# A change to a kernel

A Trainium2 kernel in raw Bass. Each change is traced through the code before it is run; then its result is given, and at the end why.

## The inputs

From the reference program:

~~~python
D_MODEL = 1024
BATCH = 1
SEQ = 256
DEPTH = 2
CTX_LEN = 256
GRID_W = 64
CONV_DIM = 512
CONV_K = 31
NA_HEADS = 8
HEAD_DIM = 64
NA_DIM = NA_HEADS * HEAD_DIM
NA_KH_MAX = 8
NA_KW = 16
ROPE_THETA = 10000.0
FFN_DIM = 2816
FFN_CONV_K = 3
N_BRANCH = 2
EPS = 1e-6
GLU_END = 2 * CONV_DIM
QKV_END = GLU_END + 3 * NA_DIM
IN_DIM = QKV_END + N_BRANCH * D_MODEL
N_MIXERS = 2
SB_HEADS = 16
SB_HEAD_DIM = D_MODEL // SB_HEADS
Q_BLOCK = 128
D_RNN = (D_MODEL * 5) // 4
LRU_BLOCKS = 10
LRU_BLOCK_W = D_RNN // LRU_BLOCKS
CONV_W = 4
LRU_C = 8.0
D_FF = ((8 * D_MODEL // 3 + 127) // 128) * 128
N_SUB = 3
MACARON_W = 0.5
N_SB_LAYERS = (DEPTH + 1) // 2
N_LRU_LAYERS = DEPTH // 2
_drawn_inputs = setup_inputs
def setup_inputs(seed=0):
    out = dict(first_inputs(seed))
    for name, value in second_inputs(seed + 1).items():
        if name != "x":
            out[name + "_2"] = value
    return out
def setup_inputs(seed=0):
    import zlib
    import numpy as np
    out = dict(_drawn_inputs(seed))
    spreads = {}
    factors = {'norm1_g': 8.0,
     'conv_dw_b': 6.096,
     'conv_ln_g': 8.0,
     'conv_ln_b': 8.0,
     'na_rpb': 8.0,
     'norm2_g': 5.443,
     'ffn_dw_b': 4.849,
     'lru_b_r_2': 7.524,
     'lru_b_i_2': 3.331,
     'final_norm_g_2': 2.803}
    for name, (base, spread) in spreads.items():
        noise = np.random.default_rng([zlib.crc32(name.encode()), seed]).standard_normal(out[name].shape)
        drawn = base * np.exp(spread * noise) if base else spread * noise
        out[name] = jnp.asarray(drawn.astype(out[name].dtype))
    for name, factor in factors.items():
        out[name] = (out[name] * factor).astype(out[name].dtype)
    return out
~~~

## The kernel

This version passes the check below. Parts that the changes do not touch are left out, as marked.

~~~python
from contextlib import ExitStack
from dataclasses import dataclass
import numpy as np
import concourse.bass as bass
from concourse import mybir
P = 128
D = 1024
T = 256
DC = D // P
GRID_W = 64
CONV_C, CONV_K = 4, 31
PAD = CONV_K // 2
UW = T + 2 * PAD + 2
HD = 64
NA_H, NA_C = 8, 4
SB_H = 16
FC = 22
FA = 12
RC = 10
LRU_SLAB = (3, 2)
LRU_PARTS = (range(0, 6), range(6, RC))
SLAB = 16 * P
# ... lines 23 to 26 left out
HALF = SLAB // 2
EPS = 1e-6
N_MOD_A, N_MOD_B = 6 * D // 256, 9 * D // 256
N_MOD = 2 * N_MOD_A + 2 * N_MOD_B
N_FIRST = 8
N_DOUBLE = N_MOD_A + 9
# ... lines 33 to 40 left out
def param_columns():
    at, n = {}, 0
# ... lines 43 to 50 left out
        at[name] = (n, k)
        n += k
    return at, n
PCOL, NPARAM = param_columns()
TCOL = {"ident": (0, 128), "ones": (128, 128), "ntri": (256, 128), "nones": (384, 128), "cos": (512, 256),
# ... lines 56 to 75 left out
def build(nc, a):
    plan = []
    def stage(kind, src, width, bodies, **kw):
        src = src if isinstance(src, tuple) else (src, src)
        width = width if isinstance(width, tuple) else (width, width)
        plan.append(("slabs", Stage(kind, src, width, bodies, **kw)))
# ... lines 82 to 97 stand in the diff
        norm(x, "a", l, 3, l * N_MOD_A + 20)
        stage("upa", a[f"w_up{l}"], SLAB, FC // 2, mods=l, arg=dict(l=l))
        for part in range(2):
            stage("down", a[f"w_down{l}{part}"], (FA, FC - FA)[part] * P, 4, kc=(FA, FC - FA)[part], mods=int(early),
                  arg=dict(x=x, kind="a", l=l, v=5, need=(l + 1) * N_MOD_A, part=part))
    def ffn_b(l, f, sub, mods=1):
# ... lines 104 to 136 left out
    of_kind, seen, before, n_h, n_bias, had_x = {}, {}, None, 0, 0, False
# ... lines 138 to 184 left out
    first = next(s for what, s in plan if what == "slabs")
    with ExitStack() as ctx:
        def sb(name, shape, dt=F32):
            return ctx.enter_context(nc.sbuf_tensor(name, shape, dt))
        def sem(name):
            return ctx.enter_context(nc.semaphore(name))
# ... lines 191 to 193 left out
        res = {"x": sb("x_res", [P, DC, T]), "ctx": sb("ctx_res", [P, DC, T])}
        h_hi = sb("h_hi", [P, DC, T], F32R)
        h_lo = sb("h_lo", [P, DC, T], F32R)
        e_at = -(-nc.sbuf_base // 32) * 32
        e_both = sb("e_both", [P, 2, FC, T], F32R)
        e_hi, e_lo = e_both[:, 0], e_both[:, 1]
# ... lines 200 to 205 stand in the diff
        cols = sb("cols", [P, 4, 8])
        small = sb("small", [P, 8, RC])
        arena = sb("arena", [P, 11392])
        bias = sb("bias", [P, 2, 2, 256])
        idle = sb("idle", [P, T], F32R)
# ... lines 211 to 219 left out
        dst = {"q": view(0, NA_C, T), "k": view(1024, NA_C, T), "kc": view(3072, NA_C, T),
# ... lines 221 to 233 left out
        nsq = view(0, DC, T)
# ... lines 235 to 237 left out
        l_i, l_t = e_plain[:, 0, RC:2 * RC, :], e_plain[:, 1, RC:2 * RC, :]
        assert free0 + 4096 <= 11392 and 3 * RC * T <= 11392 and 6144 + 2304 <= 11392
# ... lines 240 to 248 stand in the diff
            return par[:, at:at + n]
        def pview(name, k):
            at, n = PCOL[name]
            return par[:, at:at + n].rearrange("p (c k) -> p c k", k=k)
        def table(name):
            at, n = TCOL[name]
            return tab[:, at:at + n]
        raw_in = [[sem(f"raw_in{p}{f}") for f in range(2)] for p in range(2)]
        hi_ready, lo_ready = sem("hi_ready"), sem("lo_ready")
        half_done = sem("half_done")
# ... lines 259 to 265 stand in the diff
        updated = sem("updated")
        sq_ready, sq_added, sum_ready, log_ready, std_ready = (
            sem(k) for k in ("sq_ready", "sq_added", "sum_ready", "log_ready", "std_ready"))
        norm_ready, hn_hi, hn_lo = sem("norm_ready"), sem("hn_hi"), sem("hn_lo")
        norm_out = sem("norm_out")
        glu_sig, glu_mul = sem("glu_sig"), sem("glu_mul")
        q_copied, r_copied, q_roped, v_copied = (sem(k) for k in ("q_copied", "r_copied", "q_roped", "v_copied"))
        conv_tap = sem("conv_tap")
        ln_sum, ln_centred, ln_sq, ln_var, ln_ms, ln_std = (sem(f"ln_{k}") for k in
                                                            ("sum", "centred", "sq", "var", "ms", "std"))
        ln_scaled, ln_hi, ln_lo = sem("ln_scaled"), sem("ln_hi"), sem("ln_lo")
        bias_in = [sem("bias_in0"), sem("bias_in1")]
        att_s, att_max, att_exp, att_diag = sem("att_s"), sem("att_max"), sem("att_exp"), sem("att_diag")
        att_t, att_tc, att_o, att_hi, att_lo = (sem(f"att_{k}") for k in ("t", "tc", "o", "hi", "lo"))
        gate_copied = sem("gate_copied")
        gm_sig, gm_mul, gm_sum, gm_hi, gm_lo = (sem(f"gm_{k}") for k in ("sig", "mul", "sum", "hi", "lo"))
        up_lin, up_tap, up_silu, up_mul, up_hi, up_lo = (sem(f"up_{k}") for k in
                                                         ("lin", "tap", "silu", "mul", "hi", "lo"))
        upb_silu, upb_mul, upb_hi, upb_lo = (sem(f"upb_{k}") for k in ("silu", "mul", "hi", "lo"))
        st_z, st_ln, st_sp, st_r, st_v, st_w, st_o, st_hi, st_lo = (
            sem(f"st_{k}") for k in ("z", "ln", "sp", "r", "v", "w", "o", "hi", "lo"))
        lin_lin, lin_tap, lin_hi, lin_lo = (sem(f"lin_{k}") for k in ("lin", "tap", "hi", "lo"))
        lru_gates, lru_exp, lru_sq, lru_root, lru_y, lru_hi, lru_lo = (
            sem(f"lru_{k}") for k in ("gates", "exp", "sq", "root", "y", "hi", "lo"))
        stored, idle_set = sem("stored"), sem("idle_set")
# ... lines 291 to 316 left out
        def gate_chunks(b, p):
            at = sum(LRU_SLAB) * b + sum(LRU_SLAB[:p])
            return range(at, at + LRU_SLAB[p])
        def gate_sum(p, f, k):
            tile = (pb[0], ps_t)[f] if p == 0 else pb[1]
            return tile[:, k // 2 if p == 0 else f, T * (k % 2):T * (k % 2 + 1)]
        def wait_up(eng, s, value):
            if not isinstance(value, int) or value > 0:
# ... lines 325 to 331 stand in the diff
                    sp.dma_start(cact[:, 0, :], a["vectors"][:, 0:D]).then_inc(vec_in[0], 16)
                if k == 1:
                    sp.dma_start(res["ctx"][:], a["ctx"]).then_inc(setup_in[2], 16)
                if k == 3:
                    sp.dma_start(tab[:], a["tables"]).then_inc(setup_in[1], 16)
                    sp.dma_start(par[:], a["params"]).then_inc(setup_in[0], 16)
            def load(s, b, p):
                g, w = s.g0 + 2 * b + p, s.width[p] // 2
                j = b if s.kind == "lgate" else 2 * b + p
                for f in range(2):
# ... lines 342 to 352 stand in the diff
                    sp.wait_ge(att_max, NA_H * n_attn)
                    sp.dma_start(masks, a["masks"]).then_inc(masks_in, 16)
                if what != "slabs":
                    continue
                def body(b, is_first, last, s=s):
                    for p in range(2):
                        if not (s is first and is_first):
                            load(s, b, p)
                sweep(sp, s, body)
            for f in range(2):
                sp.wait_ge(norm_out, DC + 4 * (f + 1))
                sp.dma_start(a["y"][:, 4 * f:4 * f + 4, :], nsq[:, 4 * f:4 * f + 4, :]).then_inc(stored, 16)
# ... lines 365 to 385 stand in the diff
            def link(ins):
                chain[0] += 1
                ins.then_inc(act_chain, 1)
                act.wait_ge(act_chain, chain[0])
            def split_hi(nx, f):
                if nx is None:
                    return
                s, b, p = nx
                g, w = s.g0 + 2 * b + p, s.width[p] // 2
                act.wait_ge(raw_in[p][f], 16 * (s.g0 // 2) + 16 + 16 * b)
# ... lines 396 to 410 stand in the diff
                    act.wait_ge(eps_set, 1)
                    act.wait_ge(setup_in[2], 16)
                if n["first_x"]:
                    act.wait_ge(setup_in[3], 16)
                if not n["fused"]:
# ... lines 416 to 421 stand in the diff
                    act.wait_ge(vec_in[2], 16)
                    nc.scalar.activation(cact[:, 1, :], cact[:, 1, :], ACT.Silu).then_inc(c_ready, 1)
                if not n["fused"]:
                    act.preload_act_table_set("natural_log_exp_and_others")
                act.wait_ge(sum_ready, i + 1)
                nc.scalar.activation(nrm[:, 2, :], ps_t[:, 0, 0:T], ACT.Ln, bias=small[:, 0, 0:1], scale=1.0 / D)\
# ... lines 428 to 444 stand in the diff
                        nc.scalar.activation(scr[:, p, 0, :], pb[p][:, 1, 0:T], ACT.Sigmoid).then_inc(glu_sig, 1)
                sweep(act, s, body)
            def do_q(s):
                r = s.arg
                def body(b, is_first, last):
# ... lines 450 to 455 stand in the diff
                            wait_up(act, q_roped, e - 1)
                            o = scr[:, p, :, :]
                        else:
                            o = dst[r["dst"]][:, j:j + 2, :]
                        nc.scalar.activation(o, pb[p][:, :, 0:T], ACT.Copy, scale=r["scale"])\
                            .then_inc(r_copied if r["rope"] else q_copied, 1)
                sweep(act, s, body)
            def do_v(s):
                def body(b, is_first, last):
# ... lines 465 to 470 stand in the diff
                            .then_inc(v_copied, 1)
# ... lines 472 to 474 left out
            def do_gate(s):
# ... lines 476 to 483 left out
                for h in range(NA_H + 2):
                    if h < NA_H:
# ... lines 486 to 488 left out
                        for t in range(2):
                            ins = nc.scalar.activation(att_p[:, h % 2, t, 0:keys], att_p[:, h % 2, t, 0:keys], ACT.Exp,
                                                       bias=small[:, 4 + h % 2, t:t + 1],
                                                       accum_out=small[:, 6 + h % 2, t:t + 1])
                        ins.then_inc(att_exp, 1)
                    if 1 <= h <= NA_H:
# ... lines 495 to 499 left out
                        nc.scalar.activation(
                            att_pt[:, k % 2, 0:nk, :].rearrange("p k (t q) -> p t k q", t=2),
                            ps_t[:, :, 0:keys].rearrange("p t (k q) -> p t k q", q=P), ACT.Copy).then_inc(att_tc, 1)
                        act.wait_ge(half_done, 2 * (s.g0 + j) + 2)
                        nc.scalar.activation(gates[:, :, j, :], pb[j % 2][:, 0, :].rearrange("p (c t) -> p c t", c=2),
                                             ACT.Copy).then_inc(gate_copied, 1)
                    if h >= 2:
# ... lines 507 to 509 left out
                        nc.scalar.activation(e_hi[r:r + HD, CONV_C + k // 2, :], ps_o[r:r + HD, k % 2, 0:T],
                                             ACT.Copy).then_inc(att_hi, 1)
# ... lines 512 to 516 left out
                    if h == LN_AT + 1:
                        act.wait_ge(ln_ms, i + 1)
                        link(nc.scalar.activation(ln_r[:, 2, :], ln_r[:, 0, :], ACT.Ln))
                        nc.scalar.activation(ln_r[:, 1, :], ln_r[:, 2, :], ACT.Exp, scale=-0.5).then_inc(ln_std, 1)
                for k in range(CONV_C):
                    act.wait_ge(ln_scaled, CONV_C * i + k + 1)
                    link(nc.scalar.activation(ln_y[:, k, :], cy[:, k, :], ACT.Silu, bias=pcol(f"ln_b{l}", k),
                                              scale=pcol(f"ln_g{l}", k)))
                    nc.scalar.activation(e_hi[:, k, :], ln_y[:, k, :], ACT.Copy).then_inc(ln_hi, 1)
                for f in range(4):
                    nc.scalar.activation(gates[:, :, 2 * f:2 * f + 2, :], gates[:, :, 2 * f:2 * f + 2, :],
                                         ACT.Sigmoid).then_inc(gm_sig, 1)
# ... lines 529 to 534 stand in the diff
                            act.wait_ge(gm_sum, 2 * s.e0 + k + 1)
                            nc.scalar.activation(e_hi[:, 8 + k, :], scr2[:, 0, f, :], ACT.Copy).then_inc(gm_hi, 1)
                sweep(act, s, body)
            def do_residual(s):
                x = res[s.arg["x"]]
                n = 2 if s.kind == "out" else 1
                def squares(j):
                    for q in range(n):
                        k = n * j + q
                        act.wait_ge(updated, s.x0 + k + 1)
# ... lines 545 to 550 stand in the diff
                            split_hi(following(s, b, p, last), 1)
                            squares(2 * b + p)
                        else:
                            prepare(split_hi, s, b, p, last)
# ... lines 555 to 558 left out
            def do_upa(s):
                l = s.arg["l"]
                taps, fb = pview(f"ffn_w{l}", 3), pview(f"ffn_b{l}", 1)
                def step(b, p, last, has_tail):
# ... lines 563 to 565 left out
                    if has_tail:
                        act.wait_ge(up_tap, 4 * e)
                        nc.scalar.activation(scr[:, 1 - p, 1, :], scr[:, 1 - p, 1, :], ACT.Silu).then_inc(up_silu, 1)
# ... lines 569 to 572 left out
                    nc.scalar.activation(scr[:, p, 1, :], pb[p][:, 1, 0:T], ACT.Identity,
                                         bias=fb[:, FC + j, :], scale=taps[:, FC + j, 1:2]).then_inc(up_lin, 1)
                    if has_tail:
                        act.wait_ge(up_mul, e)
                        nc.scalar.activation(e_hi[:, j - 1, :], scr[:, 1 - p, 0, :], ACT.Copy).then_inc(up_hi, 1)
# ... lines 578 to 669 left out
            def do_lru(n):
                early = LRU_PARTS[0].stop + 1
# ... lines 672 to 686 left out
        def _(dve):
            chain = [0]
            def link(ins):
                chain[0] += 1
                ins.then_inc(dve_chain, 1)
                dve.wait_ge(dve_chain, chain[0])
            def split_lo(nx, f):
                if nx is None:
                    return
                s, b, p = nx
                g, w = s.g0 + 2 * b + p, s.width[p] // 2
                at = slice(HALF * f, HALF * f + w)
# ... lines 699 to 720 stand in the diff
                if s.mods == 1:
# ... lines 722 to 742 stand in the diff
            link(nc.vector.reciprocal(u_, v_))
            link(nc.vector.tensor_tensor(u_, u_, e_, ALU.mult))
# ... lines 745 to 751 left out
            link(nc.vector.tensor_tensor(p_, p_, u_, ALU.add))
# ... lines 753 to 766 stand in the diff
            def newton_rsqrt(ms, rough, t, r):
                link(nc.vector.tensor_tensor(t, ms, rough, ALU.mult))
                link(nc.vector.scalar_tensor_tensor(out=t, in0=t, scalar=-0.5, in1=rough, op0=ALU.mult, op1=ALU.mult))
                link(nc.vector.scalar_tensor_tensor(out=r, in0=t, scalar=1.5, in1=rough, op0=ALU.add, op1=ALU.mult))
            def norm_columns(n):
                kind, l, v = n["kind"], n["l"], n["v"]
                if kind in ("a", "b"):
                    wait_up(dve, hn_hi, DC * n["ih"])
                    mod_vector(n, v, 1, 0.0)
                    mod_vector(n, v + 1, 0, 1.0)
                    gain = {("a", 0): pcol(f"norm1{l}", 0, 8), ("a", 3): pcol(f"norm2{l}", 0, 8)}[(kind, v)] \
                        if kind == "a" else pcol(f"norm_b{l}", 8 * (v // 3), 8)
# ... lines 779 to 785 stand in the diff
                wait_up(dve, updated, n["x0"])
                link(nc.vector.scalar_tensor_tensor(out=t, in0=total, scalar=D * EPS, in1=rough, op0=ALU.add,
                                                    op1=ALU.mult))
# ... lines 789 to 794 stand in the diff
                        nc.vector.scalar_tensor_tensor(out=o, in0=x[:, k, :], scalar=pcol(f"final_{kind[1]}", k),
                                                       in1=nrm[:, 3, :], op0=ALU.mult, op1=ALU.mult)\
                            .then_inc(norm_out, 1)
                    if n["before"] is not None:
                        split_lo(late(n), 0)
                    return
                for k in range(DC):
# ... lines 802 to 804 left out
                for k in range(DC):
                    dve.wait_ge(hn_hi, DC * n["ih"] + k + 1)
# ... lines 807 to 812 stand in the diff
                pad_edges()
                def body(b, is_first, last):
                    for p in range(2):
                        j = 2 * b + p
                        prepare(split_lo, s, b, p, last)
# ... lines 818 to 823 left out
            def conv_piece(l, k0, i):
# ... lines 825 to 829 left out
                for n in range(n0, n1):
                    t, j = n // CONV_C, n % CONV_C
                    o, u = cy[:, j, :], u_pad[:, j, t:t + T]
                    if t == 0:
                        ins = nc.vector.tensor_scalar(o, u, w[:, j, 0:1], pcol(f"conv_b{l}", j), ALU.mult, ALU.add)
                    else:
                        dve.wait_ge(conv_tap, base + n - CONV_C + 1)
                        ins = nc.vector.scalar_tensor_tensor(out=o, in0=u, scalar=w[:, j, t:t + 1], in1=o,
# ... lines 838 to 868 left out
            def do_gate(s):
# ... lines 870 to 872 left out
                for h in range(NA_H + 2):
                    if h < NA_H:
                        dve.wait_ge(att_s, a0 + h + 1)
                        wait_up(dve, att_t, a0 + h - 1)
                        for t in range(2):
# ... lines 878 to 882 left out
                            ins = nc.vector.tensor_copy(att_p[:, h % 2, t, keys - 256:keys],
# ... lines 884 to 1129 left out
            def lru_scan(f):
                part = LRU_PARTS[f]
                at = slice(part.start, part.stop)
                dve.wait_ge(lru_root, f + 1)
                link(nc.vector.tensor_tensor(l_i[:, at, :], l_i[:, at, :], l_t[:, at, :], ALU.mult))
                for j in part:
                    ins = nc.vector.tensor_tensor_scan(l_x[:, j, :], l_r[:, j, :], l_i[:, j, :], 0.0,
# ... lines 1137 to 1159 left out
            def do_lru(n):
                early = LRU_PARTS[0].stop + 1
# ... lines 1162 to 1175 left out
        def _(pe):
            ones = table("ones")
            pe.wait_ge(setup_in[1], 16)
            pe.wait_ge(idle_set, 1)
            def mm3(out, l, r, start, stop):
# ... lines 1181 to 1186 stand in the diff
            def freed(s, b, p):
                j = 2 * b + p
                return {"glu": lambda: (glu_mul, s.e0 + j + 1), "q": lambda: (q_copied, s.e0 + j + 1),
                        "qr": lambda: (r_copied, s.e0 + j + 1), "v": lambda: (v_copied, s.e0 + j + 1),
                        "gate": lambda: (gate_copied, s.e0 + j + 1), "merge": lambda: (gm_mul, 2 * (s.e0 + j + 1)),
# ... lines 1192 to 1194 left out
            def chunks(s, b, p, f):
# ... lines 1196 to 1198 left out
                if s.kind == "out":
                    at = 8 if s.arg["kind"] == "a" else 0
                    return [(e_hi[:, at + k, :], e_lo[:, at + k, :]) for k in range(DC)]
                if s.kind == "down":
                    at, n = FA if part == 1 else 0, s.kc // 2
# ... lines 1204 to 1236 left out
            def half(s, b, p, f, is_first):
                g = s.g0 + 2 * b + p
                pe.wait_ge(lo_ready, 2 * g + f + 1)
                if s.kind == "v":
                    for k in range(4 * f, 4 * f + 4):
                        for t in range(2):
                            x = [h[:, k, t * P:(t + 1) * P] for h in (h_hi, h_lo)]
                            w = [v[:, p, 256 * k:256 * (k + 1)] for v in (w_hi, w_lo)]
                            ins = mm3(pb[p][:, t, 0:256], x, w, k == 0, k == DC - 1)
                else:
                    xs = chunks(s, b, p, f)
                    n, one = len(xs), s.kind == "down"
                    for k, x in enumerate(xs):
# ... lines 1250 to 1266 left out
                        ins = mm3(o, (w_hi[:, p, c:c + P], w_lo[:, p, c:c + P]), x, start, stop)
                ins.then_inc(half_done, 1)
            def slab_after_norm(s):
                ih = s.after["ih"]
                pe.wait_ge(lo_ready, 2 * s.g0 + 2)
                for k in range(DC):
                    pe.wait_ge(hn_hi, DC * ih + k + 1)
# ... lines 1274 to 1277 left out
                for k in range(DC):
                    pe.wait_ge(hn_lo, DC * ih + k + 1)
                    for f in range(2):
                        c = HALF * f + P * k
                        ins = nc.tensor.matmul(pb[0][:, f, 0:T], w_hi[:, 0, c:c + P], h_lo[:, k, :], start=False,
                                               stop=k == DC - 1)
                        if k == DC - 1:
                            ins.then_inc(half_done, 1)
# ... lines 1286 to 1291 stand in the diff
                            slab_after_norm(s)
                        else:
                            for f in range(2):
# ... lines 1295 to 1300 stand in the diff
                    sum_squares(n["i"], DC - 2, False, False)
                    ins = sum_squares(n["i"], DC - 1, False, True)
                else:
# ... lines 1304 to 1309 stand in the diff
            def do_gate(s):
                n_ = s.arg
                i, is_ctx, a0 = n_["i"], n_["ctx"], NA_H * n_["i"]
# ... lines 1313 to 1317 left out
                for h in range(NA_H + 2):
                    j, k1, k2 = h - 1, h - 1, h - 2
                    slab = 1 <= h <= NA_H
                    if h < NA_H:
                        wait_up(pe, att_max, a0 + h)
                        c, r = h // 2, HD * (h % 2)
                        for t in range(2):
                            q = dst["q"][r:r + HD, c, t * P:(t + 1) * P]
                            keys = [dst["kc"]] if is_ctx else [dst["k"], dst["kc"]]
                            for n_k, k_ in enumerate(keys):
                                ins = nc.tensor.matmul(pb[t][:, 1, T * n_k:T * (n_k + 1)], q, k_[r:r + HD, c, :],
                                                       start=True, stop=True)
                        ins.then_inc(att_s, 1)
                    if slab:
# ... lines 1332 to 1335 left out
                        for t in range(2):
                            for q in range(nk):
                                ins = nc.tensor.matmul(ps_t[:, t, q * P:(q + 1) * P],
# ... lines 1339 to 1341 left out
                    if h == LN_AT:
                        pe.wait_ge(conv_tap, CONV_C * CONV_K * (i + 1))
                        for k in range(CONV_C):
                            ins = nc.tensor.matmul(ps_o[:, 0, T:2 * T], ones, cy[:, k, :], start=k == 0,
                                                   stop=k == CONV_C - 1)
                        ins.then_inc(ln_sum, 1)
                    if h == LN_AT + 1:
                        for k in range(CONV_C):
                            pe.wait_ge(ln_sq, 2 * i + k // 2 + 1)
                            ins = nc.tensor.matmul(ps_o[:, 1, T:2 * T], ones, ln_y[:, k, :], start=k == 0,
# ... lines 1352 to 1355 left out
                    if h >= 2:
# ... lines 1357 to 1359 left out
                        for q in range(nk):
                            v = (dst["vc"] if is_ctx else dst["v"])[:, q, HD * k2:HD * (k2 + 1)] if q < 2 else \
                                dst["vc"][:, q - 2, HD * k2:HD * (k2 + 1)]
                            ins = nc.tensor.matmul(ps_o[r:r + HD, k2 % 2, 0:T], v, att_pt[:, k2 % 2, q, :],
# ... lines 1364 to 1417 left out
def _rows(v):
    return v.reshape(-1, P).T
# ... lines 1420 to 1423 left out
def _tables():
    t = np.zeros((P, NTAB), np.float32)
    def put(name, v):
        at, n = TCOL[name]
# ... lines 1428 to 1455 left out
def arrays_of(i):
    a = {"x": _fmajor(i["x"][0]), "ctx": _fmajor(i["ctx"][0])}
    par = np.zeros((P, NPARAM), np.float32)
    def put(name, v):
        at, n = PCOL[name]
        par[:, at:at + n] = v
    mod, bias = [], []
    for l in range(2):
# ... lines 1464 to 1490 left out
            a[f"w_dn{l}{f}1"] = _pack(i["ffn_w_down_2"][l, f][FA * P:], range(8), 1)
# ... lines 1492 to 1499 stand in the diff
    a["w_sbv"] = _pack_wide(qkv[:, 2048:])
    a["w_sbo"] = _pack(i["sb_w_o_2"][0], range(8), 2)
    a["w_lin"] = _pack(i["lru_w_in_2"][0], _pairs(RC, RC), 2)
    lg = np.stack([i["lru_w_r_2"][0], i["lru_w_i_2"][0]]).reshape(2, -1, sum(LRU_SLAB), P, P)
    for p, at in enumerate((slice(0, LRU_SLAB[0]), slice(LRU_SLAB[0], None))):
# ... lines 1505 to 1527 left out
~~~

## The check

Each version is built for the chip and then run in the instruction-level simulator with its race detector on. The run must end, and the outputs must be finite and agree with the reference within bounds. A version can fail by a data race, a semaphore race, a deadlock, NaN or inf, wrong values, a read of memory that it has not written, or a refusal by the build. The simulator fills memory that was never written with NaN and refuses most reads of bytes that still belong to an earlier tile. The race detector takes semaphore waits and drains, with what follows from them, as order. Queue order serves between TensorE's matmuls and transposes, except in the row-tile case below; on another engine it does not order a compute instruction's write after an earlier compute instruction's read, whatever the distance. It also counts as data races, when nothing orders them, two engines on one PSUM bank and 32-partition quadrant, reads included; two matmuls from different row tiles of one tiling mode into one bank and quadrant; and two Pool instructions in which different Q7 cores both read or both write the same 16 partitions, the cores being counted from each operand's start partition. A wait on an engine's compute instruction covers its earlier compute instructions. Most reads of SBUF or PSUM bytes last written under another tensor's name are refused, padding included.

## Change 1, to the kernel above

~~~diff
--- before.py
+++ after.py
@@ -82,16 +82,15 @@
     def norm(x, kind, l, v, need, dest="h"):
         plan.append(("norm", dict(x=x, kind=kind, l=l, v=v, need=need, dest=dest)))
     def layer_a(l, x):
-        dbl = l == 0 and x == "ctx"
         norm(x, "a", l, 0, l * N_MOD_A + 8)
         early = l == 0 and x == "ctx"
-        stage("glu", a[f"w_glu{l}"], SLAB, 2, mods=1)
+        stage("glu", a[f"w_glu{l}"], SLAB, 2, mods=1 + early)
         rope = x == "x"
         qk = "qr" if rope else "q"
-        stage(qk, a[f"w_q{l}"], SLAB, 1, mods=int(l == 0), arg=dict(dst="q", rope=rope, scale=HD ** -0.5, conv=(l, 0, 2)))
-        stage(qk, a[f"w_k{l}"], SLAB, 1, mods=int(early), arg=dict(dst="k" if rope else "kc", rope=rope, scale=1.0, conv=(l, 2, 4)))
+        stage(qk, a[f"w_q{l}"], SLAB, 1, mods=2 if early else int(l == 0), arg=dict(dst="q", rope=rope, scale=HD ** -0.5, conv=(l, 0, 2)))
+        stage(qk, a[f"w_k{l}"], SLAB, 1, mods=2 * early, arg=dict(dst="k" if rope else "kc", rope=rope, scale=1.0, conv=(l, 2, 4)))
         stage("v", a[f"w_v{l}"], SLAB, 1, mods=int(early), arg=dict(dst="v" if rope else "vc", conv=(l, 4, 6), heads=NA_H))
-        stage("gate", a[f"w_gate{l}"], SLAB, 4, mods=int(l == 0), arg=dict(l=l, ctx=x == "ctx"))
+        stage("gate", a[f"w_gate{l}"], SLAB, 4, mods=int(l == 0 and not early), arg=dict(l=l, ctx=x == "ctx"))
         stage("merge", a[f"w_merge{l}"], SLAB, 2, mods=1 + (l == 0))
         stage("out", a[f"w_out{l}"], SLAB, 2, mods=1 + (l == 0),
               arg=dict(x=x, kind="a", l=l, v=2, need=l * N_MOD_A + 12))
@@ -200,6 +199,7 @@
         e_plain = nc.alloc_sbuf_tensor_at("e_plain", [P, 2, FC, T], F32, offset=e_at)
         modraw = sb("modraw", [P, 2, D])
         cact = sb("cact", [P, 2, D])
+        ccol = sb("ccol", [P, DC, 2])
         modcol = sb("modcol", [P, 2, 2 * N_MOD])
         par = sb("par", [P, NPARAM])
         tab = sb("tab", [P, NTAB])
@@ -240,9 +240,9 @@
         mod_first = [e_plain[:, e, DC * k:DC * (k + 1), :].rearrange("p a b -> p (a b)")
                      .rearrange("p (c k) -> p c k", c=2) for e in range(2) for k in range(2)] \
             + [view(9216, 2, D), modraw[:]]
-        unused = res["x"][:, 0:4, :].rearrange("p a b -> p (a b)")
         pb = [ctx.enter_context(nc.psum_tensor(f"bank_pair{k}", [P, 2, 512], F32)) for k in range(2)]
         ps_t = ctx.enter_context(nc.psum_tensor("ps_t", [P, 2, 512], F32))
+        ps_mod = ps_t[:, 1, 0:4]
         ps_o = ctx.enter_context(nc.psum_tensor("ps_o", [P, 2, 512], F32))
         def pcol(name, k=0, n=1):
             at = PCOL[name][0] + k
@@ -259,7 +259,7 @@
         setup_in = [sem(f"setup_in{k}") for k in range(4)]
         first_in = [sem(f"first_in{k}") for k in range(N_FIRST)]
         mod_in = [sem("mod_in0"), sem("mod_in1")]
-        mod_done, mod_ctx_done = sem("mod_done"), sem("mod_ctx_done")
+        mod_mm, mod_done = sem("mod_mm"), sem("mod_done")
         vec_in = [sem(f"vec_in{k}") for k in range(3)]
         c_ready, masks_in, eps_set = sem("c_ready"), sem("masks_in"), sem("eps_set")
         dve_chain, act_chain = sem("dve_chain"), sem("act_chain")
@@ -325,7 +325,7 @@
                 eng.wait_ge(s, value)
         @block.sync
         def _(sp):
-            sp.dma_start(cact[:, 1, :], a["vectors"][:, D:2 * D]).then_inc(vec_in[1], 16)
+            sp.dma_start(ccol[:], a["vector_cols"]).then_inc(vec_in[1], 16)
             for k in range(6):
                 sp.dma_start(mod_first[k], a["w_mod"][k].rearrange("p (c k) -> p c k", c=2)).then_inc(first_in[k], 16)
                 if k == 0:
@@ -342,11 +342,11 @@
                     wait_up(sp, lo_ready, 2 * g - 3 + f)
                     sp.dma_start(raw[:, p, HALF * f:HALF * f + w], s.src[p][j, :, w * f:w * (f + 1)])\
                       .then_inc(raw_in[p][f], 16)
+            load(first, 0, 0)
             for k in (6, 7):
-                sp.wait_ge(mod_done, 2 * (k - 5))
+                sp.wait_ge(mod_mm, 2 * (k - 5))
                 sp.dma_start(mod_first[k - 6], a["w_mod"][k].rearrange("p (c k) -> p c k", c=2))\
                   .then_inc(first_in[k], 16)
-            load(first, 0, 0)
             load(first, 0, 1)
             for what, s in plan:
                 if what == "norm" and s["kind"] == "fa":
@@ -365,21 +365,22 @@
             sp.wait_ge(stored, 32)
         @block.gpsimd
         def _(pool):
-            def load_mod(m, c, used):
-                pool.wait_ge(mod_done, used)
+            def load_mod(m, c, freed, used):
+                pool.wait_ge(freed, used)
                 nc.gpsimd.dma_start(modraw[:, c, :], a["w_mod"][m, :, D * c:D * (c + 1)]).then_inc(mod_in[c], 16)
             nc.gpsimd.memset(idle[:].bitcast(F32), 0.0).then_inc(idle_set, 1)
             for c in range(2):
-                load_mod(N_FIRST, c, 2 * 5 + c + 1)
+                load_mod(N_FIRST, c, mod_mm, 2 * 5 + c + 1)
+            nc.gpsimd.dma_start(res["x"][:], a["x"]).then_inc(setup_in[3], 16)
+            nc.gpsimd.dma_start(cact[:, 1, :], a["vectors"][:, D:2 * D]).then_inc(vec_in[2], 16)
             with pool.Fori(N_FIRST + 1, N_DOUBLE) as m:
                 for c in range(2):
-                    load_mod(m, c, 2 * m - 1 + c)
-            pool.wait_ge(mod_ctx_done, 2 * N_DOUBLE)
-            nc.gpsimd.dma_start(res["x"][:], a["x"]).then_inc(setup_in[3], 16)
-            nc.gpsimd.dma_start(cact[:, 1, :], a["vectors"][:, 2 * D:3 * D]).then_inc(vec_in[2], 16)
-            with pool.Fori(N_DOUBLE, N_MOD) as m:
+                    load_mod(m, c, mod_mm, 2 * m - 1 + c)
+            for c in range(2):
+                load_mod(N_DOUBLE, c, mod_done, 2 * N_DOUBLE)
+            with pool.Fori(N_DOUBLE + 1, N_MOD) as m:
                 for c in range(2):
-                    load_mod(m, c, 2 * m - 1 + c)
+                    load_mod(m, c, mod_done, 2 * m - 1 + c)
         @block.scalar
         def _(act):
             chain = [0]
@@ -396,15 +397,24 @@
                 wait_up(act, half_done, 2 * g - 3 + f)
                 nc.scalar.activation(w_hi[:, p, HALF * f:HALF * f + w], raw[:, p, HALF * f:HALF * f + w], ACT.Copy)\
                     .then_inc(hi_ready, 1)
-            for v in (1, 0):
-                act.wait_ge(vec_in[v], 16)
-                nc.scalar.activation(cact[:, v, :], cact[:, v, :], ACT.Silu).then_inc(c_ready, 1)
+            act.wait_ge(vec_in[1], 16)
+            nc.scalar.activation(ccol[:], ccol[:], ACT.Silu).then_inc(c_ready, 1)
+            act.wait_ge(vec_in[0], 16)
+            nc.scalar.activation(cact[:, 0, :], cact[:, 0, :], ACT.Silu).then_inc(c_ready, 1)
             act.wait_ge(setup_in[0], 16)
             lam = pcol("lru_lam", 0, RC)
             link(nc.scalar.activation(small[:, 0, :], lam, ACT.Abs))
             nc.scalar.activation(small[:, 1, :], small[:, 0, :], ACT.Exp, scale=-1.0).then_inc(c_ready, 1)
-            for g, f in ((0, 0), (0, 1), (1, 0)):
-                split_hi((first, 0, g), f)
+            def mod_copy(m):
+                act.wait_ge(mod_mm, 2 * m + 2)
+                nc.scalar.activation(modcol[:, :, bass.ds(2 * m, 2)], ps_mod.rearrange("p (c v) -> p v c", c=2), ACT.Copy)\
+                    .then_inc(mod_done, 2)
+            def mod_copies(s, b, p):
+                if s.m0 < N_DOUBLE:
+                    if s.mods == 2:
+                        mod_copy(s.m0 + 2 * b + p)
+                    if s.mods == 1 and p == 1:
+                        mod_copy(s.m0 + b)
             def do_norm(n):
                 i, x = n["i"], res[n["x"]]
                 if i == 0:
@@ -416,6 +426,9 @@
                     wait_up(act, updated, n["x0"])
                     wait_up(act, hn_lo, DC * n["ih"])
                     wait_up(act, norm_out, DC * n["outs"])
+                    if i == 0:
+                        for m in range(2):
+                            mod_copy(m)
                     for k in range(DC):
                         nc.scalar.activation(nsq[:, k, :], x[:, k, :], ACT.Square).then_inc(sq_ready, 1)
                 if n["x"] == "x" and n["kind"] == "a" and (n["l"], n["v"]) == (0, 3):
@@ -428,17 +441,26 @@
                     .then_inc(log_ready, 1)
                 act.wait_ge(log_ready, i + 1)
                 nc.scalar.activation(nrm[:, 1, :], nrm[:, 2, :], ACT.Exp, scale=-0.5).then_inc(std_ready, 1)
+                if i == 0:
+                    for m in range(2, N_FIRST):
+                        if m == 6:
+                            split_hi((first, 0, 0), 0)
+                            split_hi((first, 0, 0), 1)
+                        mod_copy(m)
                 if n["dest"] == "h":
                     for k in range(DC):
                         act.wait_ge(norm_ready, DC * n["ih"] + k + 1)
                         nc.scalar.activation(h_hi[:, k, :], nsq[:, k, :], ACT.Identity, bias=cols[:, 1, k:k + 1])\
                             .then_inc(hn_hi, 1)
+                if i == 0:
+                    split_hi((first, 0, 1), 0)
                 if n["before"] is not None:
                     split_hi(late(n), 0)
             def do_glu(s):
                 def body(b, is_first, last):
                     for p in range(2):
                         g, e = s.g0 + 2 * b + p, s.e0 + 2 * b + p
+                        mod_copies(s, b, p)
                         prepare(split_hi, s, b, p, last)
                         act.wait_ge(half_done, 2 * g + 2)
                         wait_up(act, glu_mul, e - 1)
@@ -450,6 +472,7 @@
                     for p in range(2):
                         g, e = s.g0 + 2 * b + p, s.e0 + 2 * b + p
                         j = 2 * (2 * b + p)
+                        mod_copies(s, b, p)
                         prepare(split_hi, s, b, p, last)
                         act.wait_ge(half_done, 2 * g + 2)
                         if r["rope"]:
@@ -465,6 +488,7 @@
                     for p in range(2):
                         g = s.g0 + 2 * b + p
                         j = 256 * (2 * b + p)
+                        mod_copies(s, b, p)
                         prepare(split_hi, s, b, p, last)
                         act.wait_ge(half_done, 2 * g + 2)
                         nc.scalar.activation(dst[s.arg["dst"]][:, :, j:j + 256], pb[p][:, :, 0:T], ACT.Copy)\
@@ -529,6 +553,7 @@
             def do_merge(s):
                 def body(b, is_first, last):
                     for p in range(2):
+                        mod_copies(s, b, p)
                         prepare(split_hi, s, b, p, last)
                         for f in range(2):
                             k = 2 * (2 * b + p) + f
@@ -545,6 +570,7 @@
                         nc.scalar.activation(nsq[:, k, :], x[:, k, :], ACT.Square).then_inc(sq_ready, 1)
                 def body(b, is_first, last):
                     for p in range(2):
+                        mod_copies(s, b, p)
                         if s.norm_i is None:
                             prepare(split_hi, s, b, p, last)
                         elif last and p == 1:
@@ -699,22 +725,8 @@
                 dve.wait_ge(hi_ready, 2 * g + f + 1)
                 nc.vector.tensor_tensor(w_lo[:, p, at], raw[:, p, HALF * f:HALF * f + w], w_hi[:, p, at].bitcast(F32),
                                         ALU.subtract).then_inc(lo_ready, 1)
-            def columns(m, tile, v, vec, in_place, arrived=None, halves=(0, 1)):
-                done = (mod_done, mod_ctx_done)[v]
-                for c in halves:
-                    if arrived is not None:
-                        dve.wait_ge(mod_in[c], arrived)
-                    if not in_place:
-                        wait_up(dve, done, 2 * m + c)
-                    nc.vector.scalar_tensor_tensor(out=tile[:, c, :] if in_place else unused, in0=tile[:, c, :],
-                                                   scalar=1.0, in1=cact[:, vec, :], op0=ALU.mult, op1=ALU.mult,
-                                                   accum_out=modcol[:, v, bass.ds(2 * m + c, 1)]).then_inc(done, 1)
             def mods(s, b, p):
-                if s is first and b == 0:
-                    for m in range(2 + 3 * p, 5 + 3 * p):
-                        columns(m, mod_first[m % 6], 0, 0, True)
-                    if p == 1:
-                        one_mod(s.m0, s.m0)
+                if s.m0 < N_DOUBLE:
                     return
                 if s.mods == 2:
                     one_mod(s.m0 + 2 * b + p, s.m0)
@@ -722,21 +734,16 @@
                     one_mod(s.m0 + b, s.m0, (p,))
             def one_mod(m, m0, halves=(0, 1)):
                 at = m if isinstance(m, int) else m0
-                if at < N_DOUBLE:
-                    columns(m, modraw, 1, 1, False, 16 * (m - N_FIRST + 1), halves)
-                if at >= 2 * N_MOD_A:
-                    dve.wait_ge(c_ready, 4)
-                columns(m, modraw, 0, int(at >= 2 * N_MOD_A), True, 16 * (m - N_FIRST + 1), halves)
+                vec = int(at >= 2 * N_MOD_A)
+                dve.wait_ge(c_ready, 4 if vec else 2)
+                for c in halves:
+                    dve.wait_ge(mod_in[c], 16 * (m - N_FIRST + 1))
+                    nc.vector.scalar_tensor_tensor(out=modraw[:, c, :], in0=modraw[:, c, :], scalar=1.0,
+                                                   in1=cact[:, vec, :], op0=ALU.mult, op1=ALU.mult,
+                                                   accum_out=modcol[:, 0, bass.ds(2 * m + c, 1)]).then_inc(mod_done, 1)
             def pad_edges():
                 link(nc.vector.memset(u_pad[:, :, 0:PAD], 0.0))
                 link(nc.vector.memset(u_pad[:, :, PAD + T:UW], 0.0))
-            dve.wait_ge(c_ready, 1)
-            for m in range(N_FIRST):
-                dve.wait_ge(first_in[m], 16)
-                columns(m, mod_first[m % 6], 1, 1, False)
-                if m < 2:
-                    dve.wait_ge(c_ready, 2)
-                    columns(m, mod_first[m % 6], 0, 0, True)
             dve.wait_ge(c_ready, 3)
             e_, u_, v_, p_ = small[:, 1, :], small[:, 2, :], small[:, 3, :], small[:, 0, :]
             link(nc.vector.tensor_scalar(v_, e_, 2.0, None, ALU.add))
@@ -753,14 +760,12 @@
             link(nc.vector.tensor_scalar(small[:, 2, :], p_, 8.0, None, ALU.mult))
             link(nc.vector.tensor_scalar(small[:, 3, :], p_, -8.0, None, ALU.mult))
             nc.vector.memset(small[:, 0, :], EPS).then_inc(eps_set, 1)
-            for g, f in ((0, 0), (0, 1), (1, 0)):
-                split_lo((first, 0, g), f)
             def mod_vector(r, v, out, plus):
                 if r["kind"] == "a":
                     base, bcol, w = 48 * r["l"], pcol(f"b_ada{r['l']}", 8 * v, 8), 1 if r["x"] == "ctx" else 0
                 else:
                     base, bcol, w = 96 + 72 * r["l"], pcol(f"mod_b{r['l']}", 8 * v, 8), 0
-                dve.wait_ge(mod_ctx_done if w else mod_done, 2 * r["need"])
+                dve.wait_ge(mod_done, 2 * r["need"])
                 src = modcol[:, w, base + 8 * v:base + 8 * v + 8]
                 link(nc.vector.scalar_tensor_tensor(out=cols[:, out, :], in0=src, scalar=plus, in1=bcol,
                                                     op0=ALU.add, op1=ALU.add))
@@ -779,7 +784,7 @@
                     link(nc.vector.tensor_tensor(cols[:, 0, :], cols[:, 0, :], gain, ALU.mult))
             def do_norm(n):
                 i, x, kind = n["i"], res[n["x"]], n["kind"]
-                if not n["fused"]:
+                if not n["fused"] and i > 0:
                     norm_columns(n)
                 total, rough, t, r = ps_t[:, 0, 0:T], nrm[:, 1, :], nrm[:, 2, :], nrm[:, 3, :]
                 dve.wait_ge(std_ready, i + 1)
@@ -789,6 +794,10 @@
                 link(nc.vector.scalar_tensor_tensor(out=t, in0=t, scalar=-0.5 / D, in1=rough, op0=ALU.mult,
                                                     op1=ALU.mult))
                 link(nc.vector.scalar_tensor_tensor(out=r, in0=t, scalar=1.5, in1=rough, op0=ALU.add, op1=ALU.mult))
+                if i == 0:
+                    split_lo((first, 0, 0), 0)
+                    split_lo((first, 0, 0), 1)
+                    norm_columns(n)
                 if n["dest"] != "h":
                     for k in range(DC):
                         o = x[:, k, :] if n["dest"] == "x" else nsq[:, k, :]
@@ -807,6 +816,8 @@
                     nc.vector.scalar_tensor_tensor(out=h_lo[:, k, :], in0=nsq[:, k, :], scalar=cols[:, 1, k:k + 1],
                                                    in1=h_hi[:, k, :].bitcast(F32), op0=ALU.add,
                                                    op1=ALU.subtract).then_inc(hn_lo, 1)
+                if i == 0:
+                    split_lo((first, 0, 1), 0)
                 if n["before"] is not None:
                     split_lo(late(n), 0)
             def do_glu(s):
@@ -1181,6 +1192,28 @@
                 nc.tensor.matmul(out, l[0], r[0], start=start, stop=False)
                 nc.tensor.matmul(out, l[0], r[1], start=False, stop=False)
                 return nc.tensor.matmul(out, l[1], r[0], start=False, stop=stop)
+            def pe_mod(m, tile, halves=(0, 1), arrived=None):
+                for c in halves:
+                    if arrived is not None:
+                        pe.wait_ge(mod_in[c], arrived)
+                    if c == 0:
+                        wait_up(pe, mod_done, 2 * m)
+                    for k in range(DC):
+                        ins = nc.tensor.matmul(ps_mod[:, 2 * c:2 * c + 2], tile[:, c, P * k:P * (k + 1)], ccol[:, k, :],
+                                               start=k == 0, stop=k == DC - 1)
+                    ins.then_inc(mod_mm, 1)
+            def mods(s, b, p):
+                if s.m0 < N_DOUBLE:
+                    if s.mods == 2:
+                        m = s.m0 + 2 * b + p
+                        pe_mod(m, modraw, (0, 1), 16 * (m - N_FIRST + 1))
+                    if s.mods == 1:
+                        m = s.m0 + b
+                        pe_mod(m, modraw, (p,), 16 * (m - N_FIRST + 1))
+            def first_mods(ms):
+                for m in ms:
+                    pe.wait_ge(first_in[m], 16)
+                    pe_mod(m, mod_first[m % 6])
             def sum_squares(i, k, start, stop):
                 pe.wait_ge(sq_ready, DC * i + k + 1)
                 return nc.tensor.matmul(ps_t[:, 0, 0:T], ones, nsq[:, k, :], start=start, stop=stop)
@@ -1286,6 +1319,7 @@
             def do_slabs(s):
                 def body(b, is_first, last):
                     for p in range(2):
+                        mods(s, b, p)
                         operands_ready(s, b, p, is_first)
                         free_banks(s, b, p, is_first)
                         if s.after is not None and is_first and p == 0:
@@ -1295,6 +1329,9 @@
                                 half(s, b, p, f, is_first)
                 sweep(pe, s, body)
             def do_norm(n):
+                if n["i"] == 0:
+                    pe.wait_ge(c_ready, 1)
+                    first_mods(range(0, 2))
                 if n["fused"]:
                     pe.wait_ge(sq_added, ADDS * (n["fused_i"] + 1))
                     sum_squares(n["i"], 0, True, False)
@@ -1304,6 +1341,8 @@
                     for k in range(DC):
                         ins = sum_squares(n["i"], k, k == 0, k == DC - 1)
                 ins.then_inc(sum_ready, 1)
+                if n["i"] == 0:
+                    first_mods(range(2, N_FIRST))
                 if n["dest"] != "y":
                     for k in range(IDLE_MM):
                         nc.tensor.matmul(ps_o[:, 1, 0:T], idle[:, 0:P], idle[:], start=True, stop=True)
@@ -1492,8 +1531,11 @@
         bias.append(_relative_bias(i["na_rpb"][l]))
     a["w_mod"] = np.concatenate([_pack_rows(i["w_ada"][l]) for l in range(2)]
                                 + [_pack_rows(i["mod_w_2"][l]) for l in range(2)], 0)
-    vectors = np.concatenate([i["c"][0], i["c_ctx"], i["c_2"][0]])
-    a["vectors"] = np.ascontiguousarray(np.broadcast_to(vectors, (P, 3 * D)))
+    for m in range(N_DOUBLE):
+        w = i["w_ada"][m // N_MOD_A][:, 256 * (m % N_MOD_A):256 * (m % N_MOD_A + 1)]
+        a["w_mod"][m] = w.reshape(DC, P, 2, P).transpose(1, 2, 0, 3).reshape(P, 2 * D)
+    a["vectors"] = np.ascontiguousarray(np.broadcast_to(np.concatenate([i["c"][0], i["c_2"][0]]), (P, 2 * D)))
+    a["vector_cols"] = np.ascontiguousarray(np.stack([_rows(i["c"][0]), _rows(i["c_ctx"])], 2))
     qkv = i["sb_w_qkv_2"][0]
     a["w_sbq"] = _pack(qkv, range(8), 2)
     a["w_sbk"] = _pack(qkv, range(8, 16), 2)
~~~

### Trace

1. Hunks in order.
 - Plan: new `mods` for glu, q, k and gate of the early ctx layer; `dbl` removed.
 - SBUF: new `ccol` [128, 8, 2]. PSUM: `ps_mod = ps_t[:, 1, 0:4]`, in the second bank of `ps_t`; `unused` removed.
 - Semaphores: `mod_mm` replaces `mod_ctx_done`.
 - SP: loads `ccol`; loads slab (0,0) before weight blocks 6 and 7; those loads wait on `mod_mm`.
 - Pool: `modraw` loads wait on `mod_mm` below N_DOUBLE and on `mod_done` after; `res["x"]` and `cact[:, 1]` load earlier.
 - ACT: Silu on `ccol`, `mod_copy` from `ps_mod` to `modcol`, three initial splits moved into norm 0, copies in five stage bodies.
 - DVE: `columns` and the first eight blocks removed; `one_mod` serves only late blocks; norm 0 takes its columns later.
 - PE: `pe_mod`, `mods`, `first_mods`.
 - Host: `w_mod[0:33]` repacked, `vectors` shortened, `vector_cols` added.

2. Block count. N_MOD_A = 24, N_DOUBLE = 33, N_FIRST = 8. Is 33 still a stage boundary? The new ctx layer takes: glu 4 (8..11), q 2 (12,13), k 2 (14,15), v 1 (16), gate 0, merge 4 (17..20), out 4 (21..24). That ends at 25. The old counts 2+1+1+1+4+4+4 also reach 25. `down` takes 4+4 with `mods=int(early)`, giving 25..32, and `upa` has `mods=l`, zero. The plan order is left out. The old Pool loaded `res["x"]` only after `mod_ctx_done` reached 66, so in the passing kernel all 33 blocks preceded the first x norm. The boundary holds.

3. Does every early stage have both sides? PE calls `mods` in `do_slabs`. ACT calls `mod_copies` in glu, q (also k), v, merge and residual (out and down). Gate now has zero early blocks, matching its lack of either call. DVE returns on `if s.m0 < N_DOUBLE`. Closed.

4. Arithmetic. The host gives `[p, c, k, q]` from row 128k+p, column 256m+128c+q. PE uses `tile[:, c, P*k:P*(k+1)]` as stationary [128,128] and `ccol[:, k, :]` as moving [128,2], so `out[q, v]` is the sum over rows for column 256m+128c+q. `_rows` puts element 128k+p at [p, k], matching. `ps_mod` is ordered (c v), and the copy's `"p (c v) -> p v c"` lands in `modcol[:, v, 2m+c]`. v=1 is `c_ctx`, as `mod_vector` expects. Blocks 24..32 use `w_ada[1]`. Values agree.

5. Operand legality. `ccol`, `modraw` and `e_plain` are F32, in SBUF, and the output is fp32 PSUM within one bank. The c=1 group's `start` clears the bank's written bits, not c=0's data (the Trainium skill, PSUM page), and c=0's accumulation is already finished. Later PE writes overwrite with their own start. ACT reads all four columns after both groups. Closed.

6. `.then_inc(mod_done, 2)` is on a compute instruction. The Trainium skill's overview lists compute semaphores as incrementing by 1. Would 2 be refused or miscounted? No printed line shows a limit in the builder; counts are even where ACT supplies them: blocks 0..32 give 66. This stays a small doubt, not a traced failure.

7. Norm 0, order of engines. PE: `c_ready` 1, block 0 (`mod_mm` 2), block 1 waits `mod_done` 2. ACT: `mod_copy(0)` waits 2, `mod_copy(1)` waits 4, then squares. PE sums, raises `sum_ready`, and block 2 waits `mod_done` 4. ACT does Ln and Exp, copies 2..5, splits slab (0,0), copies 6 and 7. Could the split block 6? It needs only `raw_in`, and SP issues `load(first, 0, 0)` without a binding wait (2g−3+f is negative). SP then waits `mod_mm` 2 and 4, both early. No cycle.

8. DVE in norm 0: after `std_ready` it computes r, waits `hi_ready` 1 and 2 for the low splits, then `mod_done` 16. ACT reaches `mod_copy(7)` without needing these. Then ACT waits `norm_ready`, which DVE supplies. The (0,1) half 0 split follows on both sides, so split order is still (0,0,0), (0,0,1), (0,1,0), and `lo_ready` keeps its meaning. PE's `slab_after_norm` needs `lo_ready` 2 only. `eps_set` comes after `c_ready` 3, given before norm 0. Closed.

9. Glu trips. At (0,0) PE does block 8: `mod_in` 16, `mod_done` 16. ACT's `mod_copy(8)` waits `mod_mm` 18. At (0,1) block 9 waits `mod_done` 18, supplied at the beginning of ACT's (0,0) body. ACT's copy always waits on PE's `mods`, which precedes that step's `half`, so ACT blocks no slab it must itself prepare for that point. At (1,1), block 11 waits 22. For v, p=0 writes half 0 and p=1 half 1 of block 16; ACT copies at p=1 on 34. In the last `down`, block 32 waits 64 and is copied on 66. No deadlock.

10. Buffers. Pool's first `modraw` load waits 11+c, which is block 5, half c, the last use as `mod_first[5]`. Block 9 waits 17 and 18; block 32 waits 63 and 64. Block 33 waits `mod_done` 66; block 34 waits 67 and 68, set by DVE's `one_mod(33)`. SP's blocks 6 and 7 overwrite tiles 0 and 1 after `mod_mm` 2 and 4. The `e_plain` and arena tiles are reused by ACT after `mod_copy(7)`, and by DVE after `mod_done` 16. Squares use arena 0..2047, clear of 9216. Closed.

11. Mixed incrementers of `mod_done`: can DVE satisfy an ACT threshold? DVE's first increment needs `mod_in` 16·26, a DMA issued only after 66. So ACT's 66 all precede it. No semaphore race.

12. PSUM bank. Norm sums and DVE's `total` use `ps_t[:, 0]`; the mod products use bank 1. ACT's read against PE's next block is gated by `wait_up(pe, mod_done, 2 * m)` at c=0. For split halves, c=1 follows with no read in between. Gate transposes also write `ps_t[:, t]`: could they meet the copy of block 16? They need the exponentials ACT produces after that copy; the exact wait is left out, but the attention data flow requires it. Could merge's block 17 meet ACT's last `att_tc` read? PE's final value matmul at h=9 reads `att_pt`, which that copy writes, so PE must already have waited. Closed on the data flow.

13. Moved inputs. `ccol` waits `vec_in[1]` before Silu and PE waits `c_ready` 1. `cact[:, 0]` is count 2, and `one_mod` waits 2. `cact[:, 1]` is now loaded only by Pool, with `vec_in[2]` then count 4. `res["x"]` lost its scratch user, so the early load is free. Growth is 64 bytes per partition.

14. Riskiest access: `pe_mod` writing `ps_mod` beside ACT reads in a bank shared with attention. The `mod_done` wait closes it for copies, and attention's own chain for the gate. Remaining doubts are the increment of 2 and the unprinted plan. The forecast is a pass.

Verdict before the run: it passes the check (chance of passing: 84 in 100).

### Result

The version passed the check. It also gave the right result on a Trainium2 chip.

## Why change 1 passed

A near version deadlocked:

~~~text
DeadlockException: Deadlock detected!
simulate(): machine quiescent with 49 timeline(s) still parked — deadlock:
  core 0 I-13276: parked on SemWait { wait: SyncWait { sync_type: semaphore, id: 122, ant_name: Some("mod_done"), wait_mode: sem_ge_imm, wait_value: Some(2), wait_reg: None }, receive_overhead_ns: 29 }
  core 0 I-2129: parked on SemWait { wait: SyncWait { sync_type: semaphore, id: 121, ant_name: Some("mod_mm"), wait_mode: sem_ge_imm, wait_value: Some(11), wait_reg: None }, receive_overhead_ns: 8 }
[cut]
~~~

From that version to this one (the hunks that bear on the fault; 3 others are left out):

~~~diff
--- before.py
+++ after.py
@@ -343,9 +343,9 @@
                     sp.dma_start(raw[:, p, HALF * f:HALF * f + w], s.src[p][j, :, w * f:w * (f + 1)])\
                       .then_inc(raw_in[p][f], 16)
+            load(first, 0, 0)
             for k in (6, 7):
                 sp.wait_ge(mod_mm, 2 * (k - 5))
                 sp.dma_start(mod_first[k - 6], a["w_mod"][k].rearrange("p (c k) -> p c k", c=2))\
                   .then_inc(first_in[k], 16)
-            load(first, 0, 0)
             load(first, 0, 1)
             for what, s in plan:
@@ -406,6 +406,4 @@
             link(nc.scalar.activation(small[:, 0, :], lam, ACT.Abs))
             nc.scalar.activation(small[:, 1, :], small[:, 0, :], ACT.Exp, scale=-1.0).then_inc(c_ready, 1)
-            for g, f in ((0, 0), (0, 1), (1, 0)):
-                split_hi((first, 0, g), f)
             def mod_copy(m):
                 act.wait_ge(mod_mm, 2 * m + 2)
@@ -446,4 +444,7 @@
                 if i == 0:
                     for m in range(2, N_FIRST):
+                        if m == 6:
+                            split_hi((first, 0, 0), 0)
+                            split_hi((first, 0, 0), 1)
                         mod_copy(m)
                 if n["dest"] == "h":
@@ -452,4 +453,6 @@
                         nc.scalar.activation(h_hi[:, k, :], nsq[:, k, :], ACT.Identity, bias=cols[:, 1, k:k + 1])\
                             .then_inc(hn_hi, 1)
+                if i == 0:
+                    split_hi((first, 0, 1), 0)
                 if n["before"] is not None:
                     split_hi(late(n), 0)
~~~

The easiest place to break is start-up. PE's block 1 waits `wait_up(pe, mod_done, 2 * m)`, which is 2, and only ACT's `mod_copy(0)` supplies it. SP's `sp.wait_ge(mod_mm, 2 * (k - 5))` needs 4 at `k` = 7, so it needs block 1 too.

In the near version ACT ran `for g, f in ((0, 0), (0, 1), (1, 0))` before any copy. Its first split waits `raw_in[0][0]`, but SP issued `load(first, 0, 0)` only after the `mod_mm` 4 wait. PE waited for ACT, ACT for SP, SP for PE. The message shows `mod_done` at 2, likely PE's block 1, and `mod_mm` at 11, likely Pool's first `load_mod`, held up behind it. The SP and ACT entries are cut.

This version drops ACT's early splits and puts slab (0,0) at `if m == 6:`, after copies 0 to 5, and the third split after the `h_hi` writes. Moving the load up alone would not do: the third early split needs `load(first, 0, 1)`, still after the `mod_mm` 4 wait (not run). The rule comes from the code: an engine must not wait, ahead of its own increment, on work which needs that increment.

The trace in hindsight. Step 7 decided it: it orders ACT's copies 0 and 1 ahead of the splits and finds `load(first, 0, 0)` without a binding wait, which is the point where the near version hung. The counts 17 blocks to 25, 33 at the end of `down`, 66, 11+c and 16·26 all recount.

The result settles step 6's doubt for this kernel: `.then_inc(mod_done, 2)` on ACT worked in the simulator and on the chip, though the Trainium skill's overview says compute semaphores increment by 1. Step 12 rested on attention waits left out, and step 2 on the unprinted plan order; the pass supports both. Step 14 named the `ps_mod` bank as riskiest, while the near version broke at start-up.

To carry over. When work is handed to an engine whose copies release the next block, list that engine's earlier waits and check, through the DMA queue's own waits, that none of them needs that release.
